# A change to a kernel

A Trainium2 kernel in Tile. Each change is traced through the code before it is run; then its result is given, and at the end why.

## The inputs

From the reference program:

~~~python
D_MODEL = 1024
BATCH = 1
SEQ = 512
DEPTH = 2
HEAD_DIM = 64
GM_GROUPS = 4
GM_CHUNK = 128
GM_WIDTH = GM_GROUPS * HEAD_DIM
DA_HEADS = 4
DA_QK_DIM = HEAD_DIM // 2
DA_V_DIM = HEAD_DIM
DA_QK_WIDTH = DA_HEADS * 2 * DA_QK_DIM
DA_WIDTH = DA_HEADS * DA_V_DIM
NSA_HEADS = 8
NSA_KV_GROUPS = 2
NSA_WIDTH = NSA_HEADS * HEAD_DIM
NSA_KV_WIDTH = NSA_KV_GROUPS * HEAD_DIM
CMP_LEN = 32
CMP_STRIDE = 16
CMP_HIDDEN = 256
SLC_LEN = 64
SLC_TOPK = 16
WIN = 512
FORCE_BONUS = 1000.0
Q_BLOCK = 128
SLC_Q_BLOCK = 64
D_FF = 2816
ROPE_THETA = 10000.0
EPS = 1e-6
N_MOD = 9
D_MIX = GM_WIDTH + DA_WIDTH + NSA_WIDTH
IN_WIDTHS = (GM_WIDTH, GM_WIDTH,
             DA_QK_WIDTH, DA_QK_WIDTH, DA_WIDTH,
             NSA_WIDTH, NSA_KV_WIDTH, NSA_KV_WIDTH, NSA_KV_WIDTH,
             NSA_KV_WIDTH, NSA_KV_WIDTH, NSA_KV_WIDTH, 3 * NSA_HEADS)
D_IN = 2 * GM_WIDTH + 2 * DA_QK_WIDTH + DA_WIDTH + NSA_WIDTH + 6 * NSA_KV_WIDTH + 3 * NSA_HEADS
DEPTH_2 = 1
D_MIX_2 = D_MODEL
def setup_inputs(seed=0):
    out = dict(first_inputs(seed))
    for name, value in second_inputs(seed + 1).items():
        if name != "x":
            out[name + "_2"] = value
    return out
def setup_inputs(seed=0):
    import zlib
    import numpy as np
    out = dict(_drawn_inputs(seed))
    spreads = {}
    factors = {'gm_ln_g': 5.217, 'da_lambda': 8.0, 'da_sub_g': 4.984, 'nsa_cmp_pe': 28.253}
    for name, (base, spread) in spreads.items():
        noise = np.random.default_rng([zlib.crc32(name.encode()), seed]).standard_normal(out[name].shape)
        drawn = base * np.exp(spread * noise) if base else spread * noise
        out[name] = __import__('jax').numpy.asarray(drawn.astype(out[name].dtype))
    for name, factor in factors.items():
        out[name] = (out[name] * factor).astype(out[name].dtype)
    return out
~~~

## The kernel

This version passes the check below. Parts that the changes do not touch are left out, as marked.

~~~python
import math
from contextlib import ExitStack
from itertools import zip_longest
import numpy as np
import concourse.bass as bass
import concourse.tile as tile
from concourse import mybir
F32 = mybir.dt.float32
F32R = mybir.dt.float32r
BF = mybir.dt.bfloat16
I32 = mybir.dt.int32
U32 = mybir.dt.uint32
AF = mybir.ActivationFunctionType
OP = mybir.AluOpType
AX = mybir.AxisListType
P = 128
S = 512
D = 1024
KT = D // P
NT = S // P
# ... lines 21 to 30 left out
NE = 128
AHEAD = 2
GT = 128
# ... lines 34 to 67 left out
def _constants():
# ... lines 69 to 71 left out
    c["ident"] = np.eye(P, dtype=f)
# ... lines 73 to 89 left out
    c["bone"] = np.repeat(np.eye(2, dtype=f), HD, axis=0)
# ... lines 91 to 103 left out
    c["iota"] = np.tile(np.arange(P, dtype=f), (P, 1))
    return c
def _layout(inp):
# ... lines 107 to 151 left out
    a["keys"] = inp["peer_keys_2"][0].reshape(16, NE, P).transpose(2, 0, 1)
    a["pu"] = inp["peer_u_2"][0].reshape(NE, NE, KT, P).transpose(1, 3, 2, 0)
    a["purows"] = inp["peer_u_2"][0]
    a["pv"] = inp["peer_v_2"][0].reshape(NE, NE, D)
    return {k: np.ascontiguousarray(v) for k, v in a.items()}
class Net:
    def __init__(self, tc, A, es):
# ... lines 159 to 165 left out
        self.dram = es.enter_context(tc.tile_pool(name="dram", bufs=1, space=bass.MemoryType.DRAM))
# ... lines 167 to 170 left out
        self.ident = c.tile([P, P], F32, name="ident")
        nc.gpsimd.dma_start(self.ident, A["ident"])
# ... lines 173 to 175 left out
        nc.vector.tensor_copy(self.identb, self.ident)
        md = self.t32("mdf")
# ... lines 178 to 185 left out
    def pools(self, es, blocks, banks):
# ... lines 187 to 190 left out
        self.psum = es.enter_context(tc.tile_pool(name="ps", bufs=1, space=bass.MemoryType.PSUM))
# ... lines 192 to 197 left out
    def t32(self, name, bufs=None):
        return self.tmp.tile([P, S], F32, name=name, tag="t", bufs=bufs or 6)
    def bank(self, name="bank", tag=None):
        tag = tag or self.main
        return self.psum.tile([P, S], F32, name=name, tag=tag, bufs=self.banks[tag])
# ... lines 203 to 223 left out
    def proj(self, src, X, nk=KT, tag=None, n=S, engine=None):
        ps = self.bank("proj", tag)[:, :n]
# ... lines 226 to 233 left out
    def proj_parts(self, src, X, tag, done):
        st = {}
        def part(ks):
            if not st:
                st["ps"] = self.bank("proj", tag)
# ... lines 239 to 246 left out
    def proj_nat(self, src, X, width, nk, evict):
        ps = [self.bank("pnat") for _ in range(NT)]
# ... lines 249 to 258 left out
    def rsqrt(self, v, n):
# ... lines 260 to 262 left out
        g = self.sm(n, "rsg", I32)
        nc.vector.tensor_scalar(g, v.bitcast(I32), 1, None, op0=OP.logical_shift_right)
        nc.vector.tensor_scalar(y.bitcast(I32), g, -1.0, float(0x5F3759DF), op0=OP.mult, op1=OP.add)
        nc.vector.tensor_scalar(v, v, -0.5, None, op0=OP.mult)
        for _ in range(3):
            nc.vector.tensor_mul(t, y, v)
            nc.vector.tensor_mul(t, t, y)
            ins = nc.vector.scalar_tensor_tensor(y, t, 1.5, y, op0=OP.add, op1=OP.mult)
        self.rooted = ins.ins
        return y
    def token_sums(self, tiles):
        ps = self.bank("tsum")
# ... lines 275 to 279 left out
    def spread(self, r):
        ps = self.bank("spread")
        for t in range(NT):
            self.nc.tensor.matmul(ps[:, t * P:(t + 1) * P], lhsT=r[:, t:t + 1].to_broadcast([P, P]), rhs=self.ident,
                                  start=True, stop=True)
        return ps
    def pre_sum(self, tiles, name):
        if len(tiles) < 3:
            return tiles
        acc = self.t32(name, bufs=None)
# ... lines 290 to 293 left out
    def square_sums(self, tiles):
        nc = self.nc
        acc = None
        for k, a in enumerate(tiles):
            sq = self.t32("sq")
# ... lines 299 to 304 left out
    def rms_stats(self, tiles, eps):
        ss = self.square_sums(tiles)
        v = self.sm(NT, "ms")
        self.nc.vector.tensor_scalar(v, ss, 1.0 / (P * len(tiles)), eps, op0=OP.mult, op1=OP.add)
        return self.spread(self.rsqrt(v, NT))
    def affine_split(self, k, y, scale, shift, f, hi, lo, engine=None):
# ... lines 311 to 316 left out
        else:
            nc.vector.tensor_scalar(f, y, scale, shift, op0=OP.mult, op1=OP.add)
        (engine or nc.vector).tensor_sub(lo, f, hi.bitcast(F32))
    def grow(self, d, ps, g, acc, s=slice(0, S), engine=None):
        nc = self.nc
        x = self.x[d][:, s]
        nc.vector.scalar_tensor_tensor(x, ps, g[:, d:d + 1], x, op0=OP.mult, op1=OP.add)
# ... lines 324 to 327 left out
        sq = self.t32("sq")[:, :x.shape[1]]
# ... lines 329 to 331 left out
    def handover(self, jobs, g, acc, nxt):
# ... lines 333 to 339 left out
        X = [self.new_pair() for _ in range(KT)]
        out = []
        def job(h):
            b = [self.bank("proj", "S") for _ in range((len(jobs) + 1) // 2)]
# ... lines 344 to 352 left out
        def stats(h):
            b = st[h] = self.bank("stat", "T")
# ... lines 355 to 358 left out
            nc.vector.tensor_scalar(v, b[:, S // 2:S // 2 + ts], 1.0 / D, EPS, op0=OP.mult, op1=OP.add)
            rb[h] = self.rsqrt(v, ts)
        def widen(h):
            for t in range(ts):
                nc.tensor.matmul(st[h][:, t * P:(t + 1) * P], lhsT=rb[h][:, t:t + 1].to_broadcast([P, P]),
                                 rhs=self.ident, start=True, stop=True)
        def operand(h, k):
            x = self.x[k][:, half[h]]
            y = self.t32("y")[:, half[0]]
            nc.vector.tensor_mul(y, x, st[h][:, half[0]])
            self.affine_split(k, y, gain[:, k:k + 1], None if shift is None else shift[:, k:k + 1],
                              x if keep else self.t32("hf")[:, half[0]], X[k][0][:, half[h]], X[k][1][:, half[h]])
# ... lines 371 to 393 left out
        out += [self.bank("proj", t) for t in "FOS"]
# ... lines 395 to 407 left out
    def bcast_load(self, t, src, n):
        self.nc.gpsimd.dma_start(t, bass.AP(tensor=src.tensor, offset=src.offset, ap=[[0, P], [1, n]]))
    def start(self):
        nc, A, c = self.nc, self.A, self.const
        src = A["c"]
        cb = [self.t32("cb") for _ in range(2)]
        for h, t in enumerate(cb):
            nc.sync.dma_start(t, bass.AP(tensor=src.tensor, offset=src.offset + h * S, ap=[[0, P], [1, S]]))
# ... lines 416 to 433 left out
    def ada_steps(self, l, n):
# ... lines 435 to 447 left out
        if kind == 1:
            nc.vector.scalar_tensor_tensor(self.gain[:, l, i], m, 1.0, self.normg[:, l, i], op0=OP.add, op1=OP.mult)
# ... lines 450 to 457 left out
    def ada_columns(self, l, i, k):
# ... lines 459 to 467 left out
        ins = nc.vector.scalar_tensor_tensor(self.gain[:, l, i, k:k + 1], m[:, 1:], 1.0, self.normg[:, l, i, k:k + 1],
                                             op0=OP.add, op1=OP.mult)
# ... lines 470 to 476 left out
    def opening(self, l, s, units):
# ... lines 478 to 480 left out
        W, raws, X = [], {}, []
# ... lines 482 to 494 left out
        ts = self.bank("tsum", "F")
        for k in range(0, KT, 2):
            sq = [self.t32("sq") for _ in range(2)]
# ... lines 498 to 505 left out
        with self.tc.issue_after(first):
            v = self.sm(NT, "ms")
            nc.vector.tensor_scalar(v, ts[:, :NT], 1.0 / D, EPS, op0=OP.mult, op1=OP.add)
            rb = self.spread(self.rsqrt(v, NT))
        after = self.rooted
# ... lines 511 to 513 left out
        ps = [self.bank("proj", t) for t in ("S", "S", "S", "S", "T", "T", "O", "F")]
# ... lines 515 to 517 left out
        for k in range(KT):
# ... lines 519 to 525 left out
            y = self.t32("y")
# ... lines 527 to 529 left out
            f, scale, shift = self.t32("hf"), self.gain[:, l, i, k:k + 1], self.modv(l, 3 * i)[:, k:k + 1]
# ... lines 531 to 541 left out
    def ffn(self, l, s, begun, nxt):
        nc, A = self.nc, self.A
        i = 2 * s
        X, begun = begun or self.opening(l, s, 8)
        G = []
        for f in range(NF):
# ... lines 548 to 554 left out
            sg = self.t32("sg")
            nc.scalar.activation(sg, p[0], AF.Silu)
            a = self.t32("ga")
# ... lines 558 to 576 left out
    def rope(self, ps, cos, sin, rot, out, done=None, n=S, scale=1.0, early=True):
        nc = self.nc
        z = self.t32("rz")[:, :n]
# ... lines 580 to 585 left out
        a = self.t32("ra")[:, :n]
        nc.gpsimd.tensor_mul(a, z, cos)
        def rest():
            rp = self.bank("rp", "T")[:, :n]
            for i, (r, v) in enumerate(parts):
                nc.tensor.matmul(rp, lhsT=r, rhs=v, start=i == 0, stop=i == len(parts) - 1)
            b = self.t32("rb")[:, :n]
# ... lines 593 to 603 left out
    def compress(self, ps, pe):
        nc = self.nc
        xc = [self.blk(name="xc").rearrange("p (a b) -> p a b", b=64) for _ in range(2)]
        for par in range(2):
            for g in range(2):
                src = ps[g * HD:(g + 1) * HD, :]
                for h in range(2):
                    v = bass.AP(tensor=src.tensor, offset=src.offset + par + 16 * h,
# ... lines 612 to 617 left out
        for h in range(2):
            xv = xc[h][:, :, :2 * NCMP]
            nc.gpsimd.tensor_tensor(xv, xv, pe[:, h * 8:(h + 1) * 8, None].to_broadcast([P, 8, 2 * NCMP]), op=OP.add)
            nc.gpsimd.memset(xc[h][:, :, 2 * NCMP:], 0.0)
        return xc
    def compress_hidden(self, l, xc, done):
        nc, A = self.nc, self.A
        hp = self.bank("hp", "F")[:, :256]
# ... lines 626 to 635 left out
        def turn():
            z, e = self.t32("hz")[:, :256], self.t32("he")[:, :256]
            nc.scalar.activation(z, hp, AF.Copy)
            nc.scalar.activation(e, hp, AF.Exp, scale=-1.0)
            nc.vector.tensor_scalar(e, e, 1.0, None, op0=OP.add)
# ... lines 641 to 643 left out
        def flip(z):
            tp = self.bank("tp")
            for half in range(2):
                nc.tensor.transpose(tp[:, half * P:(half + 1) * P], z[:, half * P:(half + 1) * P], self.ident)
# ... lines 648 to 664 left out
    def causal_exp(self, q, k, ng, su):
        nc = self.nc
        b = [self.bank("sc", "S") for _ in range(3)]
# ... lines 668 to 678 left out
        for i in (3, 2, 0, 1):
            c = slice(i, i + 1)
            nc.vector.tensor_reduce(ng[:, c], ps[i], axis=AX.X, op=OP.max, negate=True)
            nc.scalar.activation(pr[i], ps[i], AF.Exp, bias=ng[:, c], accum_out=su[:, c])
        return pr
    def causal_maps(self, q, k, rows, ng, su):
        nc = self.nc
        pr = [[None] * NT for _ in rows]
        def part(tiles):
            bank = [self.bank("sc", "S") for _ in rows]
            ps = [{} for _ in rows]
            t = [{} for _ in rows]
            for m in range(2):
                p = self.blk(name="p")
                for i, o in tiles:
                    ps[m][i], t[m][i] = bank[m][:, o:o + (i + 1) * P], p[:, o:o + (i + 1) * P]
            for m in range(2):
                i, o = tiles[0]
                d = bank[m][:, o + i * P:][:, :len(tiles) * P]
# ... lines 698 to 704 left out
            for i, _ in tiles:
                for m in range(2):
                    c = slice(i, i + 1)
                    nc.vector.tensor_reduce(ng[m][:, c], ps[m][i], axis=AX.X, op=OP.max, negate=True)
# ... lines 709 to 719 left out
    def keys_first(self, pr):
        nc = self.nc
        b = [self.bank("tp", "T") for _ in range(3)]
        t = [self.blk(name="pt") for _ in range(3)]
        place = [(0, 0, S), (1, 0, 384), (2, 0, 0), (2, 256, 384)]
        for kb, (bi, of, n) in enumerate(place):
            for i in range(kb, NT):
                c = of + (i - kb) * P
                nc.tensor.transpose(b[bi][:, c:c + P], pr[i][:, kb * P:(kb + 1) * P], self.ident)
# ... lines 729 to 731 left out
    def mix(self, l, begun, nxt):
# ... lines 733 to 735 left out
        X, begun = begun
# ... lines 737 to 781 left out
        def ev_b(t, ps):
# ... lines 783 to 785 left out
            nc.vector.tensor_scalar(g, g, 1.0, None, op0=OP.add)
            nc.vector.reciprocal(g, g)
        def ev_a(t, ps):
# ... lines 789 to 793 left out
            nc.vector.tensor_reduce(mu, v3, axis=AX.X, op=OP.add)
            nc.vector.tensor_scalar(mu, mu, 1.0 / HD, None, op0=OP.mult)
            nc.vector.tensor_tensor(v3, v3, mu[:, :, None].to_broadcast([P, 4, HD]), op=OP.subtract)
            sq = self.t32("vsq")[:, :256]
            nc.gpsimd.tensor_mul(sq, v[:, :256], v[:, :256])
            nc.vector.tensor_reduce(vst[:, t * 4:(t + 1) * 4], sq.rearrange("p (g d) -> p g d", d=HD), axis=AX.X,
                                    op=OP.add)
# ... lines 801 to 804 left out
        def cmp_keys(hk):
            kcp = self.bank("kcp")
# ... lines 807 to 811 left out
            f = self.t32("rf")[:, :32]
# ... lines 813 to 817 left out
        def cmp_values(hv):
            vp = self.bank("vp")
# ... lines 820 to 832 left out
        def p_d(n, ps=None):
            f = self.t32("rf")
# ... lines 835 to 839 left out
        def p_k(b, n):
            f = self.t32("rf")
# ... lines 842 to 850 left out
        def gate_norm():
            nc.vector.tensor_scalar(vst, vst, 1.0 / HD, EPS, op0=OP.mult, op1=OP.add)
# ... lines 853 to 857 left out
        def gate_mix(a):
            sp = self.bank("sp")
# ... lines 860 to 864 left out
            ya = self.t32("ya")
            nc.vector.tensor_tensor(ya.rearrange("p (n t) -> p n t", n=NT), sp.rearrange("p (n t) -> p n t", n=NT),
                                    gb[:, None, a * P:(a + 1) * P].to_broadcast([P, NT, P]), op=OP.add)
# ... lines 868 to 877 left out
        for a in range(2):
            for s in range(2):
                nc.gpsimd.dma_start(gb[s * HD:(s + 1) * HD, a * P:(a + 1) * P],
                                    bass.AP(tensor=src.tensor, offset=src.offset + (2 * a + s) * P, ap=[[0, HD], [1, P]]))
# ... lines 882 to 900 left out
        def causal_unit(j, b):
# ... lines 902 to 912 left out
            def attend():
                if b == 0:
                    acc["o", j] = self.bank("o", "O")
# ... lines 916 to 921 left out
        def cmp_unit(j):
            st = {}
            def first():
                cp = self.bank("cp", "S")
# ... lines 926 to 931 left out
                add = cadd.rearrange("p (i c) -> p i c", c=32)[:, :, None, :].to_broadcast([P, NT, 2, 32])
                nc.vector.tensor_tensor(s4, cp[:, :256].rearrange("p (i g c) -> p i g c", i=NT, c=32), add, op=OP.add)
                mx, w = self.sm(8, "mx8"), self.sm(8, "w8")
                nc.vector.tensor_reduce(mx, s3, axis=AX.X, op=OP.max)
                nc.vector.tensor_tensor(s3, s3, mx[:, :, None].to_broadcast([P, 8, 32]), op=OP.subtract)
                nc.scalar.activation(sm, sm, AF.Exp)
                nc.vector.tensor_reduce(w, s3, axis=AX.X, op=OP.add)
# ... lines 939 to 946 left out
            def second():
                tp = self.bank("tp", "T")
                for h in range(2):
                    nc.tensor.transpose(tp[:, h * P:(h + 1) * P], st["p"][:, h * P:(h + 1) * P], self.ident)
# ... lines 951 to 962 left out
        def diff_unit(h):
# ... lines 964 to 973 left out
            def combine():
# ... lines 975 to 979 left out
                for i in (3, 2, 0, 1):
                    nc.vector.scalar_tensor_tensor(p0[i], p0[i], w[:, i:i + 1], p1[i], op0=OP.mult, op1=OP.add)
            def turn():
                acc["t", h] = self.keys_first(st["p"][0])
            def attend():
                if s == 0:
                    return
                o = self.bank("o", "F")
# ... lines 988 to 998 left out
                def rest():
                    ss = self.bank("ss", "T")
# ... lines 1001 to 1004 left out
                    nc.vector.tensor_scalar(v, ss[:, :8], 1.0 / HD, EPS, op0=OP.mult, op1=OP.add)
                    r = self.rsqrt(v, 8)
                    def scale():
                        rp = self.bank("rp", "T")
                        for t in range(NT):
                            for x in range(2):
                                nc.tensor.matmul(rp[x * HD:(x + 1) * HD, t * P:(t + 1) * P],
                                                 lhsT=r[:, t * 2 + x:t * 2 + x + 1].to_broadcast([P, HD]),
                                                 rhs=self.ident, start=True, stop=True)
# ... lines 1014 to 1036 left out
    def layer_norm(self, tiles, dim):
# ... lines 1038 to 1045 left out
        nc.vector.tensor_scalar(v, self.square_sums(tiles), 1.0 / dim, LN_EPS, op0=OP.mult, op1=OP.add)
# ... lines 1047 to 1049 left out
    def centre(self, d):
        nc = self.nc
        if d == 1:
            t = self.t32("lsum")
# ... lines 1054 to 1058 left out
        for k in ((0, 1) if d == 1 else (d, ) if d > 1 else ()):
            x = self.x[k]
            nc.vector.tensor_sub(x, x, self.cen)
            sq = self.t32("sq") if k else self.csq
# ... lines 1063 to 1067 left out
    def moments(self):
        nc = self.nc
        ps = self.bank("stat")
# ... lines 1071 to 1076 left out
        nc.vector.tensor_scalar(v, ps[:, NT:2 * NT], 1.0 / D, LN_EPS, op0=OP.mult, op1=OP.add)
# ... lines 1078 to 1096 left out
    def mix2(self, begun):
        nc, A = self.nc, self.A
        X, begun = begun
# ... lines 1100 to 1124 left out
        def conf(a):
            pv, pg = tproj(a, 0), tproj(2 + a, 0)
            sg = self.t32("sg")
# ... lines 1128 to 1133 left out
            def tap(j):
                sh = CONF_W - 1 - j
                if sh == 0:
                    nc.vector.tensor_scalar(h, u, w[:, j:j + 1], V["convb"][:, a:a + 1], op0=OP.mult, op1=OP.add)
                else:
                    nc.vector.scalar_tensor_tensor(h[:, sh:], u[:, :S - sh], w[:, j:j + 1], h[:, sh:], op0=OP.mult,
                                                   op1=OP.add)
            taps.extend(lambda j=j: tap(j) for j in range(CONF_W - 1, -1, -1))
        Q, Kk, VV = {}, {}, [self.blk(name="vv") for _ in range(2)]
        def qk(a, u, scale):
            t = self.t32("qk")
# ... lines 1145 to 1155 left out
        def values():
            w = [self.unit(A["win2v"][:, c * 4:(c + 1) * 4].rearrange("p k m -> p (k m)")) for c in range(2)]
            for t in range(NT):
                ts = slice(t * P, (t + 1) * P)
                ps = self.bank("pnat")
# ... lines 1161 to 1178 left out
        def stay(a):
            banks = [self.bank("z", t) for t in "SSSSF"]
# ... lines 1181 to 1201 left out
        def weights(a):
            sp = SP[a]
            banks = [self.bank("z", t) for t in "SSSSF"]
# ... lines 1205 to 1215 left out
        def attend(a):
            op = self.bank("op", "O")
# ... lines 1218 to 1245 left out
        def pool_mix(a, cur):
            pm = self.bank("pm")
# ... lines 1248 to 1250 left out
            y = self.t32("ya")
# ... lines 1252 to 1255 left out
        def short(a):
# ... lines 1257 to 1263 left out
            for j in (1, 0):
                sh = 2 - j
                nc.vector.scalar_tensor_tensor(y[:, sh:], m[:, :S - sh], w[:, j:j + 1], y[:, sh:], op0=OP.mult,
                                               op1=OP.add)
# ... lines 1268 to 1299 left out
        for a in range(2):
            y = self.t32("y")
# ... lines 1302 to 1307 left out
        for d in range(KT):
# ... lines 1309 to 1311 left out
            nc.vector.scalar_tensor_tensor(self.x[d], self.x[d], ALPHA, ps, op0=OP.mult, op1=OP.add)
# ... lines 1313 to 1322 left out
    def resolve(self, best, pos, itop, ii, h0, nh):
# ... lines 1324 to 1331 left out
        nc.vector.tensor_reduce(sm, b3, axis=AX.X, op=OP.add)
        nc.vector.reciprocal(sm, sm)
        nc.vector.tensor_tensor(b3, b3, sm[:, :, None].to_broadcast([P, nh, 16]), op=OP.mult)
        pi, at, pf = self.t32("pi")[:, :4 * n].bitcast(U32), self.t32("at")[:, :n], self.blk(name="pf")
# ... lines 1336 to 1342 left out
        stt(by16, at, -72.0, by16, op0=OP.add, op1=OP.max)
        stt(by16, by8, -2.0, by16, op0=OP.add, op1=OP.max)
# ... lines 1345 to 1349 left out
        for q in range(nh // 2):
            for side in range(2):
                e = self.t32("eq")
                e3 = e.rearrange("p (n k) -> p n k", k=16)
                v = side * n + q * 32
                nc.vector.tensor_tensor(e3, pf[:, v:v + 32, None].to_broadcast([P, 32, 16]),
                                        self.iota[:, None, :16].to_broadcast([P, 32, 16]), op=OP.is_equal)
# ... lines 1357 to 1360 left out
                nc.vector.tensor_reduce(ii[:, w:w + 32], e3, axis=AX.X, op=OP.add)
                yield
    def route(self, X, G, begun):
        nc = self.nc
        best, pos, itop, numbers, iis = {}, {}, {}, {}, {0: self.ii0}
        for quad in range(4):
# ... lines 1367 to 1374 left out
            for t in range(NT):
# ... lines 1376 to 1380 left out
                ps = self.bank("sc", "S")
# ... lines 1382 to 1394 left out
                for at, a, n, w in CANDS:
                    nc.vector.tensor_tensor(cand[:, :, at:at + n * w].rearrange("p h (a b) -> p h a b", b=w),
                                            s1[:, :, a:a + n, None].to_broadcast([P, 2, n, w]),
                                            s2[:, :, None, :w].to_broadcast([P, 2, n, w]), op=OP.add)
# ... lines 1399 to 1402 left out
                if t == 0:
                    yield from self.resolve(best[0], pos[0], itop[0], self.ii0, quad * 2, 2)
                    q = slice(quad * 32, quad * 32 + 32)
                    nc.vector.tensor_copy(self.gates0[:, q], best[0][:, q])
                    e = self.sm(32, "enum")
                    nc.vector.scalar_tensor_tensor(e, self.ii0[:, q], float(NE), self.ii0[:, P:][:, q],
                                                   op0=OP.mult, op1=OP.add)
                    nc.vector.tensor_copy(self.experts[:, q], e)
# ... lines 1411 to 1414 left out
        for n, (t, a, b) in enumerate(BLOCKS):
# ... lines 1416 to 1419 left out
            if t not in numbers:
                ii = iis[t]
                tp = self.bank("tp", "T")
                nc.tensor.transpose(tp[:, :P], ii[:, :P], self.ident)
                nc.tensor.transpose(tp[:, P:2 * P], ii[:, P:2 * P], self.ident)
                nc.tensor.transpose(tp[:, 2 * P:3 * P], best[t], self.ident)
# ... lines 1426 to 1432 left out
            st = self.stage.tile([P, NE, BT], F32, name="st", tag="st", bufs=1)
# ... lines 1434 to 1436 left out
            for q in range(a, b, 4):
                o1, o2 = self.blk(name="o1"), self.tmp.tile([P, P, 4], BF, name="o2", tag="t", bufs=6)
                og = self.blk(name="og")
                nc.vector.tensor_tensor(four(o1), self.iota[:, None, :].to_broadcast([P, 4, P]),
# ... lines 1441 to 1445 left out
                def outer(o1=o1, og=og, q=q):
                    ps = self.bank("gp", "T")
# ... lines 1448 to 1453 left out
                    left.pop(0)()
                yield
            for f in left:
                f()
                yield
            if n == len(BLOCKS) - 1:
                self.last_gates = st
            else:
                for q in range(4):
                    nc.sync.dma_start(G[:, n, q * 32:(q + 1) * 32], st[:, q * 32:(q + 1) * 32])
                yield
    def chosen(self, XN, acc):
        nc = self.nc
        heads = [[("u", h * 16 + i) for i in range(16)] for h in range(8)]
        downs = [[("v", h * 16 + i) for i in range(16)] for h in range(8)]
        todo = heads[0] + [i for h in range(7) for i in heads[h + 1] + downs[h]] + downs[7]
        act = self.stage.tile([P, P], F32, name="act", tag="act", bufs=1)
        tables = {"u": self.A["purows"], "v": self.A["pv"].rearrange("a b d -> (a b) d")}
        flying = []
        def land():
            kind, s, row = flying.pop(0)
            a = act[:GT, s:s + 1]
            if kind == "u":
                nc.vector.scalar_tensor_tensor(row, row, 1.0, XN, op0=OP.mult, op1=OP.mult, accum_out=a)
                if s % 16 == 15:
                    w = act[:GT, s - 15:s + 1]
                    nc.scalar.activation(w, w, AF.Gelu_apprx_tanh)
                    nc.vector.tensor_mul(w, w, self.gates0[:GT, s - 15:s + 1])
            elif s == 0:
                nc.vector.tensor_scalar(acc, row, a, None, op0=OP.mult)
            else:
                nc.vector.scalar_tensor_tensor(acc, row, a, acc, op0=OP.mult, op1=OP.add)
        for kind, s in todo:
            while s >= self.known:
                yield False
            if len(flying) >= ROWS - 2:
                land()
            row = self.stage.tile([P, D], F32, name="row", tag="row", bufs=ROWS)[:GT]
            nc.gpsimd.indirect_dma_start(out=row, out_offset=None, in_=tables[kind],
                                         in_offset=bass.IndirectOffsetOnAxis(ap=self.experts[:GT, s:s + 1], axis=0))
            flying.append((kind, s, row))
            yield True
        while flying:
            land()
            yield True
        self.gathered = True
    def peer(self, out, begun):
        nc, A = self.nc, self.A
        self.phase.close()
        self.stage = self.phase.enter_context(self.tc.tile_pool(name="stage", bufs=1))
        stage = self.stage
        blocks = self.phase.enter_context(ExitStack())
        self.pools(blocks, 22, {"A": 3, "S": 1, "T": 4})
        n, last, early = S - GT, len(BLOCKS) - 1, GT // P
        G = self.dram.tile([P, last, NE, BT], F32, name="gates")
        HS = self.dram.tile([NE // 2, P, 2, n], F32, name="acts")
        cst = stage.tile([P, S], F32, name="pcst", tag="pcst")
        self.iota, self.tv, self.ti = cst[:, :P], cst[:, P:P + 128], cst[:, 256:384].bitcast(U32)
        nc.gpsimd.dma_start(self.iota, A["iota"])
        self.iota4 = self.tmp.tile([P, D], BF, name="iota4", tag="scr", bufs=1)[:, :S].rearrange("p (e t) -> p e t", t=4)
        nc.vector.tensor_copy(self.iota4, self.iota[:, :, None].to_broadcast([P, P, 4]))
        ln = cst[:, 384:400].rearrange("p (a b) -> p a b", a=2)
        nc.gpsimd.dma_start(ln, A["ln"])
        c0 = stage.tile([P, S], F32, name="c0", tag="c0")
        self.ii0, self.gates0, self.experts = c0[:, :256], c0[:, 256:384], c0[:, 384:].bitcast(I32)
        self.known, self.gathered = 0, False
        XN, vacc = self.cact[:GT], stage.tile([P, D], F32, name="vacc", tag="vacc")[:GT]
        XT = [self.cact] + [stage.tile([P, D], F32, name=f"xt{t}", tag=f"xt{t}") for t in range(1, NT)]
        stats, heads = begun
        X, begun = [], [self.bank("proj") for _ in heads]
        for k, x in self.normed(stats, ln[:, 0], ln[:, 1], lambda k: self.x[k], self.t32):
            X.append(self.new_pair())
            self.split(x, *X[k])
            c = slice(k * P, (k + 1) * P)
            for ps, (h, l) in zip(begun, heads):
                self.mm3(ps, h[:, c], l[:, c], *X[k], k == 0, k == KT - 1)
        for t in range(NT):
            for m in range(2):
                tp = self.bank("xt", "T")
                for k in range(4):
                    nc.tensor.transpose(tp[:, k * P:(k + 1) * P], self.x[m * 4 + k][:, t * P:(t + 1) * P], self.ident)
                nc.scalar.activation(XT[t][:, m * S:(m + 1) * S], tp, AF.Copy)
        work = self.route(X, G, begun)
        rows = self.chosen(XN, vacc)
        credit = pace = 0.0
        def gather(rate):
            nonlocal credit
            credit += rate
            while credit >= 1.0:
                with self.tc.issue_after(self.latest):
                    credit = credit - 1.0 if next(rows, False) else 0.0
        def routed(steps):
            nonlocal pace
            pace += steps
            while pace >= 1.0:
                pace -= 1.0
                with self.tc.issue_after(self.latest):
                    if next(work, self) is self:
                        return True
            return False
        dense = [(h[:, GT:], l[:, GT:]) for h, l in X]
        acc, started = [], set()
        def second(h, l, hi, lo, end, t):
            for i, (a, w) in enumerate(((hi, h), (lo, h), (hi, l))):
                for m in range(2):
                    q = 2 * t + m
                    nc.tensor.matmul(acc[q], lhsT=a[:, t * P:(t + 1) * P], rhs=w[:, m * S:(m + 1) * S],
                                     start=q not in started, stop=end and i == 2)
                    started.add(q)
        def both(args, end=False):
            for t in range(NT - early):
                second(*args, end, t)
        def gates(tile, j):
            g4 = tile.rearrange("p (b i t) -> p b i t", i=2, t=BT)
            nc.sync.dma_start(g4[:, :last], G[:, :, j:j + 2])
            nc.scalar.activation(g4[:, last], self.last_gates[:, j:j + 2], AF.Copy)
            return g4
        def activations(j, g):
            ps = self.proj(A["pu"][j], dense, n=n)
            nc.scalar.activation(g, ps, AF.Gelu_apprx_tanh)
        kept, over = 0, False
        while not over or kept % 2:
            g = self.t32("hg")[:, GT:]
            activations(kept, g)
            nc.scalar.dma_start(HS[kept // 2, :, kept % 2], g)
            over = over or routed(ROUTE_STEPS)
            gather(ROW_STEPS[self.known == P])
            kept += 1
        self.kept = kept
        acc += [self.bank("acc", t) for t in "TTTTSA"]
        fused, g4 = [], None
        for j in range(kept, NE):
            if j % 2 == 0:
                g4 = gates(stage.tile([P, 2 * n], F32, name="gs", tag="gs"), j)
            hs = self.blk(name="hs")[:, :n]
            activations(j, hs)
            nc.vector.tensor_mul(hs.rearrange("p (b t) -> p b t", t=BT), hs.rearrange("p (b t) -> p b t", t=BT),
                                 g4[:, :, j % 2])
            hi, lo = (v[:, :n] for v in self.new_pair())
            self.split(hs, hi, lo)
            fused.append((*self.unit(A["pv"][:, j]), hi, lo))
            gather(ROW_STEPS[2])
            if len(fused) > 1:
                both(fused.pop(0))
        for f in fused:
            both(f)
        blocks.close()
        late = self.phase.enter_context(self.tc.tile_pool(name="late", bufs=1))
        row = [self.x[i] for i in range(4)]
        for i in range(4):
            src = A["ln2"][i // 2, i % 2 * S:(i % 2 + 1) * S]
            nc.gpsimd.dma_start(row[i], bass.AP(tensor=src.tensor, offset=src.offset, ap=[[0, P], [1, S]]))
        def two(name, dt=F32, bufs=5):
            return late.tile([P, 2 * n], dt, name=name, tag=name, bufs=bufs)
        def weighted(j):
            hs = two("hs")
            nc.sync.dma_start(hs.rearrange("p (i t) -> p i t", i=2), HS[j // 2])
            g4 = gates(two("gq"), j)
            h4 = hs.rearrange("p (i b t) -> p b i t", i=2, t=BT)
            nc.vector.tensor_mul(h4, h4, g4)
            hi, lo = two("hi", F32R, 2), two("lo", F32R, 2)
            self.split(hs, hi, lo)
            return [(hi[:, i * n:(i + 1) * n], lo[:, i * n:(i + 1) * n]) for i in range(2)]
        def finish(t, halves):
            y = stage.tile([P, D], F32, name="row", tag="row", bufs=ROWS)
            parts, sq = self.sm(2, "fsum"), self.sm(2, "fsq")
            for m, v in enumerate(halves):
                c = slice(m * S, (m + 1) * S)
                nc.vector.scalar_tensor_tensor(y[:, c], XT[t][:, c], ALPHA, v, op0=OP.mult, op1=OP.add,
                                               accum_out=parts[:, m:m + 1])
            mean, var = self.sm(1, "fmean"), self.sm(1, "fvar")
            nc.vector.scalar_tensor_tensor(mean, parts[:, :1], parts[:, 1:], self.negd, op0=OP.add, op1=OP.mult)
            scr = stage.tile([P, D], F32, name="row", tag="row", bufs=ROWS)
            nc.scalar.activation(scr, y, AF.Square, bias=mean, accum_out=sq[:, :1])
            nc.vector.tensor_scalar(var, sq[:, :1], 1.0 / D, LN_EPS, op0=OP.mult, op1=OP.add)
            r = self.rsqrt(var, 1)
            mr = self.sm(1, "fmr")
            nc.vector.tensor_mul(mr, mean, r)
            for m in range(2):
                c = slice(m * S, (m + 1) * S)
                nc.scalar.activation(y[:, c], y[:, c], AF.Identity, scale=r, bias=mr)
                nc.vector.tensor_mul(y[:, c], y[:, c], row[m])
                (nc.vector if t == NT - 1 else nc.gpsimd).tensor_add(y[:, c], y[:, c], row[2 + m])
                nc.sync.dma_start(out[t * P:(t + 1) * P, c], y[:, c])
        self.negd = self.sm(1, "negd", bufs=1)
        nc.vector.memset(self.negd, -1.0 / D)
        for j in range(0, kept - 2, 2):
            for i, hl in enumerate(weighted(j)):
                both((*self.unit(A["pv"][:, j + i]), *hl))
                if not self.gathered:
                    gather(ROW_STEPS[3])
                    if self.gathered:
                        finish(0, [vacc[:, :S], vacc[:, S:]])
        ends = [(*self.unit(A["pv"][:, kept - 2 + i]), *hl) for i, hl in enumerate(weighted(kept - 2))]
        if not self.gathered:
            for _ in rows:
                pass
            finish(0, [vacc[:, :S], vacc[:, S:]])
        for t in range(NT - early):
            for i, e in enumerate(ends):
                second(*e, i == 1, t)
            finish(early + t, acc[2 * t:2 * t + 2])
def program(tc, A, out):
    with ExitStack() as es:
        net = Net(tc, A, es)
        net.start()
        net.next_phase(61, BANKS)
        def side(l, ns):
            for n in ns:
                yield from net.ada_steps(l, n)
        net.side = side(0, range(2, 9))
        def to_ffn(l, s):
            return (net.gain[:, l, 2 * s], net.modv(l, 6 * s),
                    [A[w][l, s, f] for w, f in (("wg", 0), ("wu", 0), ("wg", 1))], False)
        def to_mix(l):
            return (net.gain[:, l, 1], net.modv(l, 3),
                    [A["wint"][l, T_ORDER.index(n)] for n in ("gu0", "gu1", "nkc")], False)
        def to_second():
            return net.finalg, None, [A["win2"][u] for u in (0, 2, 1)], True
        begun = None
        for l in range(DEPTH):
            begun = net.ffn(l, 0, begun, lambda: to_mix(l))
            begun = net.mix(l, begun, lambda: to_ffn(l, 1))
            if l + 1 < DEPTH:
                net.side = side(l + 1, (1, 0, 2, 3, 4, 5, 6, 7, 8))
            begun = net.ffn(l, 1, begun, lambda: to_ffn(l + 1, 0) if l + 1 < DEPTH else to_second())
        net.peer(out, net.mix2(begun))
def kernel(**inputs):
    import concourse.bacc as bacc
    from concourse.bass_utils import run_bass_kernel_spmd
    arrays = _layout({k: np.asarray(v) for k, v in inputs.items()})
    arrays.update({k: np.ascontiguousarray(v) for k, v in _constants().items()})
    nc = bacc.Bacc("TRN2", target_bir_lowering=False, num_devices=1)
    A = {k: nc.dram_tensor(f"in_{k}", v.shape, mybir.dt.from_np(v.dtype), kind="ExternalInput").ap()
         for k, v in arrays.items()}
    out = nc.dram_tensor("out", (S, D), F32, kind="ExternalOutput").ap()
    with tile.TileContext(nc) as tc:
# ... lines 1691 to 1694 left out
~~~

## The check

Each version is built for the chip and then run in the instruction-level simulator with its race detector on. The run must end, and the outputs must be finite and agree with the reference within bounds. A version can fail by a data race, a semaphore race, a deadlock, NaN or inf, wrong values, a read of memory that it has not written, or a refusal by the build. The simulator fills memory that was never written with NaN and refuses most reads of bytes that still belong to an earlier tile. Tile gives a tile its slot at its first write; tiles of one tag take their slots in the order in which the code first writes them, while other ready work may be reordered; a deadlock over slots is found when the kernel is built.

## Change 1, to the kernel above

~~~diff
--- before.py
+++ after.py
@@ -1534,6 +1534,10 @@
                     nc.tensor.transpose(tp[:, k * P:(k + 1) * P], self.x[m * 4 + k][:, t * P:(t + 1) * P], self.ident)
                 nc.scalar.activation(XT[t][:, m * S:(m + 1) * S], tp, AF.Copy)
         work = self.route(X, G, begun)
+        GS = self.dram.tile([NE * NE * P, 1], F32, name="gsc")
+        for q in range(4):
+            nc.gpsimd.indirect_dma_start(out=GS, out_offset=bass.IndirectOffsetOnAxis(ap=self.experts[:, q:q + 1], axis=0),
+                                         in_=self.gates0[:, q:q + 1], in_offset=None, compute_op=OP.add)
         rows = self.chosen(XN, vacc)
         credit = pace = 0.0
         def gather(rate):
~~~

### Trace

1. The diff has one hunk, in `peer`, between `work = self.route(X, G, begun)` and `rows = self.chosen(XN, vacc)`.
   - It adds a DRAM tile `GS`, F32, `[NE * NE * P, 1]`, in the `bufs=1` pool `self.dram`.
   - It adds four indirect DMAs on the GpSimd queue, q = 0..3. Each takes offsets from `self.experts[:, q:q + 1]` and data from `self.gates0[:, q:q + 1]`, and scatters with `compute_op=OP.add` into `GS`.
   - No PSUM bank, SBUF tag or explicit semaphore changes.

2. Space and shapes of `GS`. 128 * 128 * 128 = 2,097,152 rows of 4 bytes make 8 MiB of DRAM, against 24 GiB of HBM. SBUF does not grow. Each DMA has 128 offsets, one per partition, and 128 one-element rows of data. `experts` is bitcast to I32, and the passing kernel uses such a column as offsets in `chosen`. A valid expert number is `ii0 * NE + second`, at most 127 * 128 + 127 = 16,383, which is below the row count. Shape and space close.

3. Engine legality. An accumulating DMA must be software-generated, and the Trainium skill's DMA page ties accumulation to GpSimd. The four are on `nc.gpsimd`, their source and destination are both F32, so there is no cast, and neither end is PSUM. This closes on that page's rule.

4. Who writes the offsets before these DMAs read them? The storage is made by `c0 = stage.tile([P, S], F32, name="c0", tag="c0")`, in pool `stage`, which was opened a few lines earlier in the same call. Then `self.ii0, self.gates0, self.experts = c0[:, :256], c0[:, 256:384], c0[:, 384:].bitcast(I32)` only makes views. The tag "c0" is separate from the tag "pcst", so the loads of `iota` and `ln` into `cst` write no byte of it.

5. Do the lines between those views and the hunk write `c0`? They are all printed. `self.known, self.gathered = 0, False` is Python state. `XN` is a view of `self.cact`, `vacc` is its own tile, and `XT` holds `self.cact` and tiles "xt1" to "xt3". The `normed` loop fills `X` and the banks in `begun`. The transposes go to bank "T", and the activation copies go to `XT[t]`. None names `c0`, `ii0`, `gates0` or `experts`.

6. Could `work = self.route(X, G, begun)` have written them, since it stands just above? The body of `route` contains `yield from self.resolve(...)` and `yield`, so the call builds a generator and traces no instruction. The writes are inside: `nc.vector.tensor_copy(self.gates0[:, q], best[0][:, q])` and `nc.vector.tensor_copy(self.experts[:, q], e)`. For quad 0 the slice is columns 0..31, which includes the four columns the hunk reads.

7. When does that body first run? At `next(work, self)` inside `routed`, called from `over = over or routed(ROUTE_STEPS)` in the `kept` loop. The hunk precedes even the definition of `routed`. On trip q = 0, columns 384 and 256 of `c0` are read with no traced write before them; q = 1, 2 and 3 read columns 385..387 and 257..259, likewise unwritten. A later write gives no read-after-write edge to an earlier read; it could only be made to wait for the read.

8. Does the passing kernel's own use keep its guard? `chosen` holds back with `while s >= self.known: yield False` before it takes `self.experts[:GT, s:s + 1]`. `known` is 0 at the hunk, and the added loop has no such test. The added reads are thus outside the protection the gather relies on.

9. What would the offsets be? `c0` has had no first write, so it has no slot filled by its own data: the bytes are the NaN fill or an earlier tile's. NaN bits read as I32 are also far outside 2,097,152 rows. Either way the fault is an invalid read, with an out-of-bounds scatter possible behind it.

10. The destination side. An accumulate reads its destination before writing it, and the printed lines never zero `GS`, so this is a second read of unwritten memory. Tokens sharing an expert would also repeat an index in one DMA, where the skill's DMA page says one addend survives. Nothing printed reads `GS` afterwards, so lost sums alone would not reach `out`.

11. Weighing. The read of `experts` and `gates0` ahead of the generator's first step is certain on every schedule and comes first; the unwritten `GS` follows within the same DMA. Duplicate indices rank last. The forecast is a failure by reading memory never written, with a refusal at build time over the slotless tile as the lesser alternative.

Verdict before the run: it reads memory that it has not written, or goes out of bounds (chance of passing: 2 in 100).

### Result

The version read memory that it had not written, or went out of bounds.

~~~text
RuntimeError: Attempt to read data for sbuf tensor c0_19132 (id: 3041) accessed memory that's potentially conflicting with
  - yl_17245 (line 196, 
~~~

## Trying a fix

Steps 6 to 9 found it: `c0_19132` (id 3041) is `c0`, read before `route`'s first step; its bytes still belong to `yl_17245`, written at line 196; the message is cut there. Scatters must follow routing; step 10's unwritten `GS` and repeated offsets need zeros and token-distinct rows.

~~~diff
--- before.py
+++ after.py
@@ -1536,7 +1536,9 @@
         work = self.route(X, G, begun)
         GS = self.dram.tile([NE * NE * P, 1], F32, name="gsc")
-        for q in range(4):
-            nc.gpsimd.indirect_dma_start(out=GS, out_offset=bass.IndirectOffsetOnAxis(ap=self.experts[:, q:q + 1], axis=0),
-                                         in_=self.gates0[:, q:q + 1], in_offset=None, compute_op=OP.add)
+        zero = self.t32("gz")
+        nc.vector.memset(zero, 0.0)
+        gz = GS.rearrange("(a p f) o -> a p (f o)", p=P, f=S)
+        for q in range(NE * NE // S):
+            nc.sync.dma_start(gz[q], zero)
         rows = self.chosen(XN, vacc)
         credit = pace = 0.0
@@ -1585,4 +1587,12 @@
             kept += 1
         self.kept = kept
+        gi = self.t32("gi")
+        nc.vector.tensor_mul(gi[:, :P], self.ident, self.iota)
+        nc.vector.tensor_reduce(gi[:, P:P + 1], gi[:, :P], axis=AX.X, op=OP.add)
+        spot = gi[:, 256:260].bitcast(I32)
+        nc.vector.tensor_scalar(spot, self.experts[:, :4], float(P), gi[:, P:P + 1], op0=OP.mult, op1=OP.add)
+        for q in range(4):
+            nc.gpsimd.indirect_dma_start(out=GS, out_offset=bass.IndirectOffsetOnAxis(ap=spot[:, q:q + 1], axis=0),
+                                         in_=self.gates0[:, q:q + 1], in_offset=None, compute_op=OP.add)
         acc += [self.bank("acc", t) for t in "TTTTSA"]
         fused, g4 = [], None
~~~

After the `kept` loop the generator has ended, so `experts` and `gates0` have traced writers. Thirty-two stores of 128 * 512 elements zero all 2,097,152 rows. Expert * 128 + token stays at most 2,097,151, exact in fp32, with no repeat inside a DMA. SBUF does not grow, since both tiles use tag "t". The remaining risks are the rearranged DRAM tile, the integer `tensor_scalar` form and the simulator's treatment of accumulating scatters; they look moderate. Chance of passing: 77 in 100.

The patched version passed the check.

The pass confirms that reads of `experts` and `gates0` after `route` has ended are accepted; it was not run on a chip. The zeroing and the new row numbers were not tested apart. No printed line reads `GS`, so agreement of `out` with the reference says nothing of the values that the scatters leave there. The patch cures the fault, but gives up sums over tokens that share an expert: each reached row gets one addend. The cause's "written at line 196" is a guess: the message gives only the line, which is left out.

## Why change 1 failed

For most reads, a tile must be written, in the order in which the code is traced, before it is read; the rule comes from the message and from `route`'s `yield`. Before the change, `while s >= self.known` held back the gather's reads of `experts`, and `gates0` was read only after those gathers.

A chip could be harmed (not run): stale bytes would serve as row numbers. The float 0.5, for example, reads as 1,056,964,608, far outside `GS`.

The trace in hindsight. Steps 6 and 7 decided it and hold. Step 5 rested on left-out bodies: `normed`, `split`, `mm3` and `new_pair` are not printed, though none is handed `c0`; the result fits it. Step 9 left open NaN fill or an earlier tile's bytes; the message settles the latter. The refusal by the build that step 11 kept as lesser did not occur. Step 10's unzeroed `GS` and repeated rows were not reached in the failing run; the patched version has neither, since it zeroes `GS` and adds the token number.

To carry over. When a change reads a buffer that a Python generator fills, check whether the generator has been advanced past that write where the new read is traced; the call that creates it issues nothing.
